# A change to a kernel

A Trainium2 kernel in Tile. Each change is traced through the code before it is run; then its result is given, and at the end why.

## The inputs

From the reference program:

~~~python
D_MODEL = 1024
BATCH = 1
SEQ = 1024
DEPTH = 1
HEAD_DIM = 64
GRID_W = 64
NA_HEADS = 8
NA_KH = 8
NA_KW = 16
DIL_CONFIGS = ((128, 1), (512, 4), (2048, 16))
DIL_HEADS_PER_GROUP = 4
DIL_HEADS = DIL_HEADS_PER_GROUP * len(DIL_CONFIGS)
DIL_QBLOCK = 64
ROT_DIM = HEAD_DIM // 4
ROPE_THETA = 500000.0
D_FF = -(-8 * D_MODEL // (3 * 256)) * 256
EPS = 1e-6
NEG_INF = -1e30
WA = NA_HEADS * HEAD_DIM
WB = DIL_HEADS * HEAD_DIM
WB_OUT = DIL_HEADS_PER_GROUP * HEAD_DIM
W_IN = 3 * WA + 3 * WB + 2 * D_MODEL
kernel_name = "hybrid_natten_dilated_gated_encoder"
f32 = jnp.float32
_drawn_inputs = setup_inputs
def setup_inputs(seed: int = 0) -> dict:
    key = jax.random.key(seed)
    ks = jax.random.split(key, 20)
    nrm = lambda k, shape, scale: jax.random.normal(k, shape, f32) * scale
    d = D_MODEL
    return {
        "x": nrm(ks[0], (BATCH, SEQ, d), 1.0),
        "c": nrm(ks[1], (BATCH, d), 1.0),
        "w_ada": nrm(ks[2], (DEPTH, d, 6 * d), 0.5 * d ** -0.5),
        "b_ada": nrm(ks[3], (DEPTH, 6 * d), 0.02),
        "g_norm1": 1.0 + nrm(ks[4], (DEPTH, d), 0.05),
        "g_norm2": 1.0 + nrm(ks[5], (DEPTH, d), 0.05),
        "w_in": nrm(ks[6], (DEPTH, d, W_IN), d ** -0.5),
        "b_gate": nrm(ks[7], (DEPTH, 2 * d), 0.02),
        "g_qa": 1.0 + nrm(ks[8], (DEPTH, HEAD_DIM), 0.05),
        "g_ka": 1.0 + nrm(ks[9], (DEPTH, HEAD_DIM), 0.05),
        "g_qb": 1.0 + nrm(ks[10], (DEPTH, HEAD_DIM), 0.05),
        "g_kb": 1.0 + nrm(ks[11], (DEPTH, HEAD_DIM), 0.05),
        "rpb": nrm(ks[12], (DEPTH, NA_HEADS, 2 * NA_KH - 1, 2 * NA_KW - 1), 0.1),
        "w_proj_a": nrm(ks[13], (DEPTH, WA, d), WA ** -0.5),
        "w_proj_b": nrm(ks[14], (DEPTH, WB_OUT, d), WB_OUT ** -0.5),
        "w_o": nrm(ks[15], (DEPTH, d, d), d ** -0.5),
        "w_ffn_in": nrm(ks[16], (DEPTH, d, 2 * D_FF), d ** -0.5),
        "w_ffn_out": nrm(ks[17], (DEPTH, D_FF, d), D_FF ** -0.5),
    }
def setup_inputs(seed=0):
    import zlib
    import numpy as np
    out = dict(_drawn_inputs(seed))
    spreads = {}
    factors = {'b_ada': 3.36,
     'g_norm1': 8.0,
     'g_norm2': 3.757,
     'b_gate': 8.0,
     'g_qa': 8.0,
     'g_ka': 8.0,
     'g_qb': 8.0,
     'g_kb': 8.0,
     'rpb': 8.0}
    for name, (base, spread) in spreads.items():
        noise = np.random.default_rng([zlib.crc32(name.encode()), seed]).standard_normal(out[name].shape)
        drawn = base * np.exp(spread * noise) if base else spread * noise
        out[name] = __import__('jax').numpy.asarray(drawn.astype(out[name].dtype))
    for name, factor in factors.items():
        out[name] = (out[name] * factor).astype(out[name].dtype)
    return out
~~~

## The kernel

This version passes the check below. Parts that the changes do not touch are left out, as marked.

~~~python
from contextlib import ExitStack
import numpy as np
import concourse.bass as bass
import concourse.tile as tile
from concourse import mybir
from concourse.masks import make_identity
from concourse._compat import with_exitstack
F32 = mybir.dt.float32
F32R = mybir.dt.float32r
AF = mybir.ActivationFunctionType
ALU = mybir.AluOpType
S = 1024
D = 1024
KT = 8
FF = 2816
FT = 22
HT = 11
EPS = 1e-6
NEG = -1e30
NRAW, NHL = 6, 10
NC, NE, HELD = 7, 13, 6
EARLY = tuple(i for k in range(6) for i in (k, k + HT))
EBANK = ("vv", "ds", "ds", "vv", "ds", "tt", "ds", "vv", "ds", "tt", "ds", "vv")
LATE = (3, 4, 5, 6, 7)
MORD = (3, 4, 5, 6, 7, 2, 0, 1)
MSIG = {0: ((2, 0), (2, 1)), 1: ((0, 0), (0, 1)), 2: ((1, 0), (1, 1))}
MKEEP = {3: 3, 4: 4, 5: 5, 6: 6, 7: 7}
MSLOT = {4: 2, 5: 0, 6: 1}
NLAND = 22
W2C = {0: (0,), 1: (1,), 2: (2, 3), 3: (4,), 4: (5,), 5: (6, 7), 6: (8,), 7: (9,), 8: (10,)}
KFIRST, KLAST, OT = (3, 4, 2, 0, 5, 6, 1, 7), (2, 0, 1, 3, 4, 5, 6, 7), 3
PP, QT, AQ, AT, AV = 100, 0, 0, 0, 0
WARM = 40
XSQ = "avavaaaa"
XSC = "ddddvvvv"
XE = ("av", "vv", "aa", "aa", "vv", "aa", "va", "va")
@with_exitstack
def hybrid_layer(ctx: ExitStack, tc: tile.TileContext, x, colp, wada1, wada2, bada2, wqkv, wg, wpa, wpb,
                 wo, w1, w2, hgain, ropeg, rope, rbias, bmask, g2r, out):
    nc = tc.nc
    def pool(name, side, **kw):
        return tc.alloc_tile_pool(name=name, bufs=1, side=side, reuse_waits="tile", **kw)
# ... lines 43 to 45 left out
    ps = tc.alloc_tile_pool(name="ps", bufs=2, space=bass.MemoryType.PSUM)
# ... lines 47 to 54 left out
    x2_d = tc.dram_tile([S, D], F32, name="x2_d")
    w1_d = tc.dram_tile([2, 4, 128, 512], F32, name="w1_d")
    e_d = tc.dram_tile([6, 2, 128, 512], F32, name="e_d")
    def bank(tag):
        return ps.tile([128, 512], F32, tag=tag, name="ps_" + tag)
    nc.scalar.preload_act_table_set("natural_log_exp_and_others")
    cp = const.tile([128, 72], F32, name="cp")
# ... lines 62 to 65 left out
    hg = const.tile([128, 4], F32, name="hg")
    nc.sync.dma_start(hg, hgain)
    ident = const.tile([128, 128], F32, name="ident")
    make_identity(nc, ident)
    ones = const.tile([128, 1], F32, name="ones")
    nc.vector.memset(ones, 1.0)
    eps = const.tile([128, 1], F32, name="eps")
    nc.vector.memset(eps, EPS)
    for i in (0, 2):
        nc.vector.scalar_tensor_tensor(hg[:, i:i + 1], hg[:, i:i + 1], 0.125, hg[:, i + 1:i + 2],
                                       op0=ALU.mult, op1=ALU.mult)
    cact = const.tile([128, 8], F32, name="cact")
    nc.scalar.activation(cact, c_c, AF.Exp, scale=-1.0)
    nc.vector.tensor_scalar(cact, cact, 1.0, None, op0=ALU.add)
    nc.vector.reciprocal(cact, cact)
    nc.vector.tensor_mul(cact, cact, c_c)
    bg1 = const.tile([128, 8], F32, name="bg1")
    nc.vector.scalar_tensor_tensor(bg1, bsc1, 1.0, g1_c, op0=ALU.add, op1=ALU.mult)
    def fview(ap):
        return ap.bitcast(F32)
    def wload(src, n):
        raw = wp.tile([128, 512], F32, tag="raw", bufs=NRAW, name="raw")
        nc.sync.dma_start(raw[:, :n], src)
        return raw[:, :n]
    def wsplit(r, eng=None):
        n = r.shape[1]
        hi = wp.tile([128, 512], F32R, tag="hi", bufs=NHL, name="whi")
        lo = wp.tile([128, 512], F32R, tag="lo", bufs=NHL, name="wlo")
        nc.scalar.activation(hi[:, :n], r, AF.Copy)
        (eng or nc.gpsimd).tensor_sub(lo[:, :n], r, fview(hi[:, :n]))
        return hi, lo
    def wslot(src, n):
        return wsplit(wload(src, n))
    def rstd(p, n, width, ss, tag):
        v = p.tile([128, width], F32, tag="rv", bufs=3, name="rv")
        y = p.tile([128, width], F32, tag="ry", bufs=3, name="ry")
        z = p.tile([128, width], F32, tag="rz", bufs=3, name="rz")
        nc.scalar.activation(y, ss, AF.Ln, scale=1.0 / n, bias=eps)
        nc.vector.tensor_scalar(v, ss, 1.0 / n, EPS, op0=ALU.mult, op1=ALU.add)
        nc.scalar.activation(y, y, AF.Exp, scale=-0.5)
        nc.vector.tensor_mul(z, y, v)
        nc.vector.scalar_tensor_tensor(z, z, -0.5, y, op0=ALU.mult, op1=ALU.mult)
        nc.vector.scalar_tensor_tensor(y, z, 1.5, y, op0=ALU.add, op1=ALU.mult)
        return y
    PASS = ((0, 0), (0, 1), (1, 0))
    h1p = pool("h1", "left")
    hT = [h1p.tile([128, KT, S], F32R, name="hT0")]
# ... lines 113 to 115 left out
    c32 = ap_.tile([128, 256], F32, tag="sq", bufs=1, name="c32").rearrange("p (k n) -> p k n", k=8)
    nc.vector.memset(c32, 0.0)
    nc.vector.tensor_copy(c32[:, :, 0], cact)
    NBIG = 7
    def big(name, shape=None, dtype=F32):
        return ap_.tile(shape or wide, dtype, tag="big", bufs=NBIG, name=name)
    yT = [ap_.tile([128, 4, S], F32, tag="qk", bufs=2, name="yT") for _ in range(2)]
    land = [big("land") for _ in range(NBIG)]
    seq = [0]
    def landing():
        seq[0] += 1
        return land[(seq[0] - 1) % NBIG]
# ... lines 128 to 131 left out
    for t in range(8):
        xt = xp_.tile([128, S], F32, name=f"xt{t}")
# ... lines 134 to 136 left out
    def load_block(k):
        wblk[k] = [landing().rearrange("p (k n) -> p k n", k=4) for _ in range(2)]
        for hf in range(2):
            nc.sync.dma_start(wblk[k][hf], wada1[k, :, hf * 4:hf * 4 + 4, :])
    def unit_load(u, k):
        return wload(wqkv[u, :, k, :], 384)
    raw0 = []
    def start_load(k):
        if k < KT:
            load_block(k)
            raw0.append(unit_load(0, k))
# ... lines 148 to 153 left out
    def x_squares(t):
        p, i = divmod(t, 2)
        if i == 0:
            ss2[p] = ap_.tile([128, 2], F32, tag="ss2", bufs=2, name="ss2")
        acc, junk = ss2[p][:, i:i + 1], hT[0][:, t, :]
        if XSQ[t] == "a":
            nc.scalar.activation(junk, xts[t], AF.Square, accum_out=acc)
        else:
            nc.vector.tensor_tensor_reduce(junk, xts[t], xts[t], 1.0, 0.0, ALU.mult, ALU.add, acc)
    def x_rstd(p):
        v, y, z = (ap_.tile([128, 2], F32, tag=f"xs{i}", bufs=2, name=f"xs{i}") for i in range(3))
        nc.scalar.activation(y, ss2[p], AF.Ln, scale=1.0 / D, bias=eps)
        nc.vector.tensor_scalar(v, ss2[p], 1.0 / D, EPS, op0=ALU.mult, op1=ALU.add)
        nc.scalar.activation(y, y, AF.Exp, scale=-0.5)
        nc.vector.tensor_mul(z, y, v)
        nc.vector.scalar_tensor_tensor(z, z, -0.5, y, op0=ALU.mult, op1=ALU.mult)
        nc.vector.scalar_tensor_tensor(y, z, 1.5, y, op0=ALU.add, op1=ALU.mult)
        xr[p] = y
    def x_scale(t):
        r = xr[t // 2][:, t % 2:t % 2 + 1]
        if XSC[t] == "d":
            xd[t] = ap_.tile([128, 128], F32, tag="stg", bufs=3, name="xd")
            nc.vector.tensor_scalar(xd[t], ident, r, None, op0=ALU.mult)
        else:
            nc.vector.tensor_scalar(xts[t], xts[t], r, None, op0=ALU.mult)
    def x_turn(t):
        for g in range(2):
            pt = xp[t, g] = bank("dvs"[t % 3])
            for i in range(4):
                src, dst = xts[t][:, (g * 4 + i) * 128:(g * 4 + i + 1) * 128], pt[:, i * 128:(i + 1) * 128]
                if XSC[t] == "d":
                    nc.tensor.matmul(dst, src, xd[t], start=True, stop=True)
                else:
                    nc.tensor.transpose(dst, src, ident)
    def x_evac(t, gs=(0, 1)):
        for g in gs:
            dst = yT[g][:, :, t * 128:(t + 1) * 128]
            src = xp[t, g].rearrange("p (k q) -> p k q", k=4)
            if XE[t][g] == "v":
                nc.vector.tensor_copy(dst, src)
            else:
                nc.scalar.activation(dst, src, AF.Copy)
    UNITS = [(0, 0), (0, 1), (1, 0), (1, 1), (2, 0), (2, 1), (3, 0), (3, 1), (3, 2), (3, 3)]
    def tok(part, k, t):
        return hT[part][:, k, t * 128:(t + 1) * 128]
    rtab = []
    def rope_tab():
        cs = ap_.tile([128, 4, 64], F32, tag="qn", bufs=5, name="cs").rearrange("p h (a b) -> p (h a) b", b=32)
        nc.sync.dma_start(cs, rope)
        tb = ap_.tile([128, 8, 2, 2, 16], F32, tag="rtab", bufs=1, name="rtab")
        for qk in range(2):
            for f in range(2):
                nc.gpsimd.tensor_tensor(tb[:, :, f, qk, :], cs[:, :, f * 16:f * 16 + 16],
                                        rg[:, qk, f, None, :].to_broadcast([128, 8, 16]), op=ALU.mult)
        return tb
    rg = const.tile([128, 2, 2, 16], F32, name="rg")
    nc.sync.dma_start(rg, ropeg)
    bm = ap_.tile([128, 512], F32, tag="bm", bufs=1, name="bmask")
# ... lines 212 to 214 left out
    def ada_row(c):
        pm = bank("t")
        nc.tensor.matmul(pm[0:1, :], ones, ada_acc[c], start=True, stop=True)
        row = wp.tile([1, 512], F32, tag="raw", bufs=NRAW, name="row")
        br = wp.tile([1, 512], F32, tag="raw", bufs=NRAW, name="brow")
        nc.sync.dma_start(br, bada2[:, c * 512:(c + 1) * 512])
        nc.vector.tensor_add(row, pm[0:1, :], br)
        nc.sync.dma_start(mod_d[c * 512:(c + 1) * 512].rearrange("(o n) -> o n", o=1), row)
    def ada_step():
# ... lines 224 to 234 left out
        if kk == 0:
            ada_acc[c] = ap_.tile([128, 512], F32, tag="acc2", bufs=1, name="acc2")
# ... lines 237 to 242 left out
    def proj_chunk(U, t, k):
        if k == 0:
            U.pd[t] = bank("d" if U.u else "t")
        pd = U.pd[t]
        for i, (a, b) in enumerate(PASS):
            nc.tensor.matmul(pd[:, :384], tok(a, k, t), U.w[k][b][:, :384],
                             start=(k == 0 and i == 0), stop=(k == KT - 1 and i == 2))
    def urgent(off):
        def deco(f):
            def g(*a):
                with tc.high_priority(off):
                    return f(*a)
            return g
        return deco
    @urgent(PP)
    def proj_post(U, t):
        pd = U.pd[t]
        qn = ap_.tile([128, 4, 64], F32, tag="qn", bufs=5, name="qn")
        U.qn[t] = qn
        pq = pd[:, :256].rearrange("p (h d) -> p h d", h=4)
        sq = ap_.tile([128, 256], F32, tag="sq", bufs=1, name="sq")
        nc.scalar.activation(sq, pd[:, :256], AF.Square)
        nc.scalar.activation(qn, pq, AF.Copy)
        ss = ap_.tile([128, 4], F32, tag="ss4", bufs=2, name="ss4")
# ... lines 267 to 269 left out
        if U.kind < 3:
            ra = ap_.tile([128, 4, 16], F32, tag="ra", bufs=2, name="ra")
            rb = ap_.tile([128, 4, 16], F32, tag="rb", bufs=2, name="rb")
# ... lines 273 to 281 left out
        else:
            vs = ap_.tile([128, 128], F32, tag="vs", bufs=2, name="vs")
# ... lines 284 to 322 left out
        nc.vector.scalar_tensor_tensor(ql, qs, g, fview(qh), op0=ALU.mult, op1=ALU.subtract)
        nc.vector.tensor_sub(kl, ks, fview(kh))
    def new_unit(u, w):
        U = Unit()
# ... lines 327 to 330 left out
        qk = ap_.tile([128, 4, S], F32R, tag="qk", bufs=2, name="qk")
        U.qk = [qk[:, i, :] for i in range(4)]
        U.v = big("v", [128, 8, 128])
        if U.kind < 3:
            U.tab = rtab[0] if rtab else None
            U.st = ap_.tile([128, 9, 4], F32, tag="st", bufs=2, name="st")
# ... lines 337 to 345 left out
    def unit_items(U):
        o = u_d[U.kind * 2 + U.pair] if U.kind < 3 else o_d[U.pair]
        res = []
        def add(slot, item, q0, nq, kb0, nkb, masks, dst):
            I = Item()
            I.U, I.item, I.q0, I.nq, I.kb0, I.nkb, I.masks, I.dst = U, item, q0, nq, kb0, nkb, masks, dst
            I.P, I.PT, I.last = [None, None], [None, None], False
            res.append((slot, I))
# ... lines 354 to 380 left out
    def at_scores(I):
        U, nq = I.U, I.nq
        nk = I.nkb * 128
        I.pS = [bank("s") for _ in range(2)]
        for i, (a, b) in enumerate(PASS):
            for h in range(2):
                hs = slice(h * 64, h * 64 + 64)
                nc.tensor.matmul(I.pS[h][:nq, :nk], U.qk[a][hs, I.q0:I.q0 + nq],
                                 U.qk[2 + b][hs, I.kb0 * 128:I.kb0 * 128 + nk], start=(i == 0), stop=(i == 2))
    @urgent(AQ)
    def at_qk(I, h):
# ... lines 392 to 394 left out
        P = I.P[h] = ap_.tile([128, 384], F32, tag="p", bufs=4, name="P")
        if U.kind < 3:
            nm, sm = U.st[:nq, I.item, h:h + 1], U.st[:nq, I.item, 2 + h:3 + h]
        else:
            sx = ap_.tile([128, 3], F32, tag="sx", bufs=4, name="sx")
# ... lines 400 to 406 left out
    def at_turn(I, h):
        nq, nkb = I.nq, I.nkb
        P = I.P[h]
        pt = bank("t")
        for i in range(nkb):
            nc.tensor.transpose(pt[:, i * 128:i * 128 + nq], P[:nq, i * 128:(i + 1) * 128], ident[:nq, :nq])
        PT = I.PT[h] = ap_.tile([128, 3, 128], F32, tag="pT", bufs=3, name="PT")
        src = pt.rearrange("p (b q) -> p b q", q=128)[:, :nkb, :nq]
        if h:
            nc.vector.tensor_copy(PT[:, :nkb, :nq], src)
        else:
            nc.scalar.activation(PT[:, :nkb, :nq], src, AF.Copy)
    @urgent(AV)
    def at_pv(I):
# ... lines 421 to 427 left out
        st = ap_.tile([128, 128], F32, tag="stg", bufs=3, name="stg")
# ... lines 429 to 448 left out
    def combine_stats():
        sa = ap_.tile([128, 8, 3, 2, 4], F32, tag="sa", bufs=1, name="sa")
        nc.sync.dma_start(sa.rearrange("p t g a c -> p t (g a c)"), stat_d.rearrange("(t p) c -> p t c", p=128))
        nM = ap_.tile([128, 8, 2, 2], F32, tag="nM", bufs=1, name="nM")
        fe = ap_.tile([128, 3, 8, 2, 2], F32, tag="fe", bufs=1, name="fe")
        tw = ap_.tile([128, 8, 2, 2], F32, tag="tw", bufs=1, name="tw")
        tot = ap_.tile([128, 8, 2, 2], F32, tag="tot", bufs=1, name="tot")
        nm = [sa[:, :, g, :, 0:2] for g in range(3)]
        sm = [sa[:, :, g, :, 2:4] for g in range(3)]
        nc.vector.tensor_tensor(nM, nm[0], nm[1], op=ALU.min)
        nc.vector.tensor_tensor(nM, nM, nm[2], op=ALU.min)
# ... lines 460 to 470 left out
    def combine_prep(i):
        pr, g, hf = i // 6, (i % 6) // 2, i % 2
        if g == 0 and hf == 0:
            cb["acc"] = big("oacc")
        ut = wp.tile([128, 512], F32, tag="raw", bufs=NRAW, name="ut")
# ... lines 476 to 487 left out
        fb = wp.tile([128, 4, 2, 64], F32, tag="raw", bufs=NRAW, name="fb")
        for hd in range(2):
            nc.vector.tensor_copy(fb[:, :, hd, :], cb["fe"][:, g, hf * 4:hf * 4 + 4, pr, hd, None]
                                  .to_broadcast([128, 4, 64]))
        cb[i] = (fb, ut, uv, cb["acc"])
    def combine_step(i):
        pr, g, hf = i // 6, (i % 6) // 2, i % 2
        fb, ut, uv, acc = cb[i]
        pf = bank("t")
        for j in range(4):
            nc.tensor.transpose(pf[:, j * 128:(j + 1) * 128], fb[:, j].rearrange("p h d -> p (h d)"), ident)
        acc = acc[:, hf * 512:hf * 512 + 512]
        n = 1 if g == 0 else (4 if g == 1 else 8)
        def v(z):
            return z if g == 0 else z.rearrange("p (i r) -> p i r", r=n)
        if g == 0:
            nc.vector.tensor_mul(acc, ut, pf)
        else:
            nc.vector.tensor_mul(v(pf), uv, v(pf))
            nc.vector.tensor_add(acc, acc, pf)
        if g == 2 and hf == 1:
            nc.sync.dma_start(o_d[4 + pr], cb[i][3])
    bm2 = bm[:, 384:512]
    def mm_set(pb, wsl, src, ksrc, n, ntot, done, hs):
        for j in range(n):
            for i, (a, b) in enumerate(PASS):
                nc.tensor.matmul(pb, wsl[a][:, j * 128:(j + 1) * 128], src[b][:, ksrc + j, hs],
                                 start=(done == 0 and j == 0 and i == 0),
                                 stop=(done + j == ntot - 1 and i == 2))
    NPRE = 11
    def gate_w(i, br):
        if (i, br) not in gw:
            gw[i, br] = [wslot(wg[i, :, 8 * br + 4 * j:8 * br + 4 * j + 4, :], 512) for j in range(2)]
    def gate_pre(n):
        i, br, hf = n // 4, (n // 2) % 2, n % 2
        hs = slice(hf * 512, hf * 512 + 512)
        st = {}
        def chunk(k):
# ... lines 526 to 528 left out
            j, kk = divmod(k, 4)
            for q, (a, b) in enumerate(PASS):
                nc.tensor.matmul(st["p"], gw[i, br][j][a][:, kk * 128:(kk + 1) * 128], hT[b][:, k, hs],
                                 start=(k == 0 and q == 0), stop=(k == 7 and q == 2))
            if k == 7:
                if hf == 0:
# ... lines 535 to 544 left out
    U = new_unit(0, w0)
    units.append(U)
    rowk = {}
    def ada_rows(k):
        if k >= KT:
            return
        pa = bank("t")
        for kk in range(8):
            j = 32 * (kk % 4)
            nc.tensor.matmul(pa[j:j + 32, :256], c32[:, kk, :], wblk[k][kk // 4][:, kk % 4, :],
                             start=(kk < 4), stop=(kk >= 4))
        start_load(k + 3)
        def copy():
            rowk[k] = ap_.tile([128, 384], F32, tag="p", bufs=4, name="rowk")[:, :256]
            nc.scalar.activation(rowk[k], pa[:, :256], AF.Copy)
        rowk[k] = copy
    sck = {}
    def ada_turn(k):
        ps_m = sck[k] = bank("t")
        for i in range(2):
            nc.tensor.matmul(ps_m[:, i:i + 1], rowk[k][:, i * 128:i * 128 + 128], ones, start=True, stop=True)
    def ada_cols(k):
        ps_m = sck[k]
        sc = sck[k] = ap_.tile([128, 2], F32, tag="sc", bufs=3, name="sc")
        nc.vector.scalar_tensor_tensor(sc[:, 0:1], ps_m[:, 0:1], g1_c[:, k:k + 1], bg1[:, k:k + 1],
                                       op0=ALU.mult, op1=ALU.add)
        nc.vector.tensor_add(sc[:, 1:2], ps_m[:, 1:2], bsh1[:, k:k + 1])
    def h_y(k):
        sc = sck[k]
        for hf in range(2):
            y = yT[k // 4][:, k % 4, hf * 512:hf * 512 + 512]
            nc.vector.tensor_scalar(y, y, sc[:, 0:1], sc[:, 1:2], op0=ALU.mult, op1=ALU.add)
    def h_parts(k):
        for hf in range(2):
            nc.scalar.activation(hT[0][:, k, hf * 512:hf * 512 + 512], yT[k // 4][:, k % 4, hf * 512:hf * 512 + 512],
                                 AF.Copy)
        for hf in range(2):
            hs = slice(hf * 512, hf * 512 + 512)
            nc.vector.tensor_sub(hT[1][:, k, hs], yT[k // 4][:, k % 4, hs], fview(hT[0][:, k, hs]))
        w0.append(wsplit(raw0[k], nc.vector))
    def start_chunk(k, ts):
        for t in ts:
            for i, (a, b) in enumerate(PASS):
                nc.tensor.matmul(U.pd[t][:, :384], tok(a, k, t), U.w[k][b][:, :384],
                                 start=(k == 0 and i == 0), stop=(k == KT - 1 and i == 2))
    x_squares(0)
    x_squares(1)
    x_rstd(0)
    x_scale(0)
# ... lines 594 to 621 left out
    ada_rows(0)
    rowk[0]()
    x_turn(6)
    ada_turn(0)
    ada_rows(1)
    x_evac(4)
    x_turn(7)
    ada_cols(0)
    xp_.release()
    h1l = pool("h1l", "left")
    hT.append(h1l.tile([128, KT, S], F32R, name="hT1"))
    x_evac(5)
    rowk[1]()
    x_evac(6)
    x_evac(7)
    ada_turn(1)
    ada_rows(2)
    h_y(0)
    h_parts(0)
    ada_cols(1)
    rowk[2]()
    h_y(1)
    h_parts(1)
    for tg, t in zip(["d", "d", "s", "s", "v", "v"], range(6)):
        U.pd[t] = bank(tg)
    for k in range(KT):
        start_chunk(k, (0, 1, 2))
        if k + 2 < KT:
            ada_turn(k + 2)
            ada_cols(k + 2)
            h_y(k + 2)
        if k + 3 < KT:
            ada_rows(k + 3)
            rowk[k + 3]()
        if k + 2 < KT:
            h_parts(k + 2)
        start_chunk(k, (3, 4, 5))
        if k == 4:
            rtab.append(rope_tab())
            U.tab = rtab[0]
    region.close()
    for t in range(6):
        proj_post(U, t)
    cur, prev, done = [], [], []
    raws = {}
    nextw = {}
    for n in range(6, 92):
        u, t = divmod(n, 8)
        if u < 10:
            if t == 0:
                units.append(new_unit(u, [nextw[u, k] for k in range(KT)]))
            U = units[u]
# ... lines 674 to 678 left out
        if u + 1 < 10:
            for k in ([0, 1, 2, 3, 4, 5, 6, 7] if n == 6 else [t] if u else []):
                raws[u + 1, k] = unit_load(u + 1, k)
            if t == 6:
                for k in range(2):
                    nextw[u + 1, k] = wsplit(raws[u + 1, k])
        if t == 2 and 1 <= u <= 10:
            for slot, I in unit_items(units[u - 1]):
                ready.setdefault(8 * u + 2 + slot, []).append(I)
# ... lines 688 to 693 left out
        def chunk():
            if chunks:
                chunks.pop(0)()
                k = 8 - len(chunks)
                if t == 7 and u + 1 < 10 and k < 8 and k >= 2:
                    nextw[u + 1, k] = wsplit(raws[u + 1, k], nc.vector if k % 2 else None)
        turns = [(units[0], tt) for tt in {8: (0, 1), 9: (2, 3), 10: (4,), 11: (5,), 12: (6,), 13: (7,)}.get(n, ())]
        if 10 <= n <= 81:
            turns.append((units[(n - 2) // 8], (n - 2) % 8))
# ... lines 703 to 709 left out
        for I in cur:
# ... lines 711 to 713 left out
        for I in done:
# ... lines 715 to 717 left out
        for I in prev:
# ... lines 719 to 723 left out
        chunk()
        if n >= 8 and (t != 7 or u > 8) and ada_state["i"] < 65:
            ada_step()
        if 1 <= ci < 13:
# ... lines 728 to 737 left out
    def sig_tile(i, br):
        z = sgp.tile(wide, F32, tag="sg", bufs=10, name="sg")
        for hf in range(2):
            sig.setdefault((i, br, hf), z[:, hf * 512:hf * 512 + 512])
# ... lines 742 to 744 left out
    sig[2, 1, 1] = sgp.tile([128, 512], F32, name="s2")
    lnd = pool("land", "right")
    def gates(i, br):
        gate_w(i, br)
        for hf in range(2):
            hs = slice(hf * 512, hf * 512 + 512)
            if i * 4 + br * 2 + hf < NPRE:
                continue
            pb = bank("ds"[br])
            for j in range(2):
                mm_set(pb, gw[i, br][j], hT, 4 * j, 4, 8, 4 * j, hs)
            nc.scalar.activation(sig[i, br, hf], pb, AF.Sigmoid, bias=bg_c[:, 8 * br + i:8 * br + i + 1])
    def sig_load(i, br, hf):
        if i * 4 + br * 2 + hf < NPRE:
            hs = slice(hf * 512, hf * 512 + 512)
            nc.sync.dma_start(sig[i, br, hf], sig_d[i, br][:, hs])
            nc.scalar.activation(sig[i, br, hf], sig[i, br, hf], AF.Sigmoid)
    mw = {}
    def merge_w(i):
        if i not in mw:
            mw[i] = wslot(wpa[i], 512), wslot(wpb[i], 256)
# ... lines 766 to 768 left out
        for hf in range(2):
# ... lines 770 to 779 left out
    def o_split():
        for pr in (4, 5, 0, 1, 2, 3):
            for hf in range(2):
                hs = slice(hf * 512, hf * 512 + 512)
                raw = wp.tile([128, 512], F32, tag="raw", bufs=NRAW, name="raw")
                nc.sync.dma_start(raw, o_d[pr][:, hs])
                hi, lo = oT[0][:, pr, hs], oT[1][:, pr, hs]
                if pr < 4:
                    hi, lo = (z[:, pr].rearrange("p (r w) -> p w r", r=16)[:, 32 * hf:32 * hf + 32] for z in oT)
                    raw = raw.rearrange("p (w r) -> p w r", r=16)
                nc.scalar.activation(hi, raw, AF.Copy)
                (nc.gpsimd if hf else nc.vector).tensor_sub(lo, raw, fview(hi))
    def w2_combos(k):
        b = {}
        for r in range(2):
            for c in range(2):
                b[r, c] = lnd.tile([128, 512], F32, tag="l", bufs=NLAND, name="l")
                nc.sync.dma_start(b[r, c], w2[(k + HT * r) * 128:(k + HT * r + 1) * 128, c * 512:c * 512 + 512])
        t1, t3, t2, t4 = b[0, 0], b[0, 1], b[1, 1], b[1, 0]
        nc.gpsimd.tensor_sub(t1, b[0, 1], b[0, 0])
        nc.vector.tensor_sub(t3, b[1, 1], b[0, 1])
        nc.gpsimd.tensor_sub(t2, b[1, 1], t1)
        nc.vector.tensor_sub(t4, b[1, 0], t2)
        for n, z in enumerate((t1, t2, t3, t4)):
            nc.sync.dma_start(w2_d[n, k], z)
    def w1_combos(n, j):
        r = [lnd.tile([128, 512], F32, tag="l", bufs=NLAND, name="l") for _ in range(4)]
        for q in range(4):
            nc.sync.dma_start(r[q], w1[j, :, 4 * q:4 * q + 4, :])
        nc.vector.tensor_add(r[3], r[2], r[3])
        nc.gpsimd.tensor_sub(r[2], r[0], r[2])
        nc.vector.tensor_sub(r[0], r[3], r[0])
        nc.gpsimd.tensor_sub(r[1], r[1], r[0])
        for q, z in enumerate((r[3], r[0], r[2], r[1])):
            nc.sync.dma_start(w1_d[n, q], z)
    wow = {}
    def wo_raw(hf, k):
        return wload(wo[k * 128:(k + 1) * 128, hf * 512:hf * 512 + 512], 512)
    def wo_keep(k):
        hi, lo = (sgp.tile(wide, F32R, tag="sg", bufs=10, name="wr") for _ in range(2))
        for hf in range(2):
            hs = slice(hf * 512, hf * 512 + 512)
            raw = wo_raw(hf, k)
            nc.scalar.activation(hi[:, hs], raw, AF.Copy)
            nc.gpsimd.tensor_sub(lo[:, hs], raw, fview(hi[:, hs]))
            wow[hf, k] = hi[:, hs], lo[:, hs]
    def wo_slot(k):
        for hf in range(2):
            wow[hf, k] = wsplit(wo_raw(hf, k), nc.vector if hf else None)
    GS = [(2, 1)] + [(i, br) for i in LATE for br in range(2)]
    for n, z in enumerate(GS):
        for y in GS[n:n + 3]:
            gate_w(*y)
        gates(*z)
        for k in W2C.get(n, ()):
            w2_combos(k)
        if n in (3, 6):
            w1_combos(n // 6, EARLY[n // 6])
        if n == max(W2C):
            lnd.release()
            op_ = pool("o", "right")
            oT = [op_.tile([128, 6, S], F32R, name=f"oT{i}") for i in range(2)]
# ... lines 842 to 845 left out
    h2T = [h2p.tile([128, KT, S], F32R, name=f"h2T{i}") for i in range(2)]
    for n, i in enumerate(MORD):
        for z in MORD[n:n + 2]:
            merge_w(z)
        merge(i)
        for z in MSIG.get(n, ()):
            sig_tile(*z)
            for hf in range(2):
# ... lines 854 to 861 left out
    wop = pool("wo", "right")
    tmp = pool("tm", "right")
    rows = {}
    for nm, off in (("gt1", 0), ("sc2", 2048), ("sh2", 1024)):
        rows[nm] = wop.tile(wide, F32, name=nm)
        nc.sync.dma_start(rows[nm], mod_d[off:off + 1024].rearrange("(o n) -> o n", o=1).to_broadcast([128, 1024]))
    g2row = tmp.tile(wide, F32, tag="tm", bufs=4, name="g2row")
    nc.sync.dma_start(g2row, g2r.to_broadcast([128, 1024]))
    nc.vector.scalar_tensor_tensor(rows["sc2"], rows["sc2"], 1.0, g2row, op0=ALU.add, op1=ALU.mult)
    tc.keep_in_program_order(nc.scalar.preload_act_table_set("natural_log_exp_and_others"))
    pend = {}
    def o_post(t, pbs):
        xt = wop.tile(wide, F32, tag="x", bufs=3, name="xt")
        nc.sync.dma_start(xt, x[t * 128:(t + 1) * 128, :])
        tm = tmp.tile(wide, F32, tag="tm", bufs=4, name="tm")
        ss2 = wop.tile([128, 2], F32, tag="ss2", bufs=3, name="ss2")
        ss = wop.tile([128, 1], F32, tag="ss", bufs=3, name="ss")
        for hf in range(2):
            hs = slice(hf * 512, hf * 512 + 512)
            nc.vector.tensor_mul(tm[:, hs], pbs[hf], rows["gt1"][:, hs])
        for hf in range(2):
            hs = slice(hf * 512, hf * 512 + 512)
            nc.vector.tensor_add(xt[:, hs], xt[:, hs], tm[:, hs])
            nc.scalar.activation(tm[:, hs], xt[:, hs], AF.Square, accum_out=ss2[:, hf:hf + 1])
        nc.sync.dma_start(x2_d[t * 128:(t + 1) * 128, :], xt)
        nc.vector.tensor_add(ss, ss2[:, 0:1], ss2[:, 1:2])
        r = rstd(wop, D, 1, ss, "x2")
        nc.vector.scalar_tensor_tensor(tm, xt, r, rows["sc2"], op0=ALU.mult, op1=ALU.mult)
        nc.gpsimd.tensor_add(tm, tm, rows["sh2"])
        pend[t] = tm
    def o_turn(t):
        tm = pend.pop(t)
        for g in range(2):
            pt = bank("t")
            for i in range(4):
                k = g * 4 + i
                nc.tensor.transpose(pt[:, i * 128:(i + 1) * 128], tm[:, k * 128:(k + 1) * 128], ident)
            hi = h2T[0][:, g * 4:g * 4 + 4, t * 128:(t + 1) * 128]
            lo = h2T[1][:, g * 4:g * 4 + 4, t * 128:(t + 1) * 128]
            src = pt.rearrange("p (k q) -> p k q", k=4)
            nc.scalar.activation(hi, src, AF.Copy)
            nc.vector.tensor_sub(lo, src, fview(hi))
    for t in range(8):
        pbs = [bank("dsv"[t % 3]) for _ in range(2)]
        ko = KFIRST if t == 0 else (KLAST if t == 7 else range(KT))
        for n, k in enumerate(ko):
            for hf in range(2):
                for a, b in PASS:
                    nc.tensor.matmul(pbs[hf], h2T[a][:, k, t * 128:(t + 1) * 128], wow[hf, k][b],
                                     start=(n == 0 and (a, b) == PASS[0]), stop=(n == KT - 1 and (a, b) == PASS[2]))
            if n == OT and t > 1:
                o_turn(t - 2)
        o_post(t, pbs)
    wj = {}
    gt = {}
    def silu_up(j, hf, a, up):
        sg = gt[j, hf] = half_tile("e", NE)
        nc.scalar.activation(sg, a, AF.Sigmoid)
        nc.vector.tensor_mul(sg, sg, a)
        nc.gpsimd.tensor_mul(sg, sg, up)
        r, k = divmod(j, HT)
        n = {(0, 0): 0, (1, 0): 1, (1, 1): 2}.get((r, hf))
        if n is not None:
            nc.sync.dma_start(ga_d[n, k], sg)
        if r == 1 and hf == 1:
            a11, a21, a12, a22 = (gt[z] for z in ((k, 0), (k, 1), (j, 0), (j, 1)))
            nc.gpsimd.tensor_add(a22, a21, a22)
            nc.gpsimd.tensor_sub(a21, a11, a21)
            nc.gpsimd.tensor_sub(a11, a22, a11)
            nc.vector.tensor_sub(a12, a12, a11)
            for n, z in enumerate((a22, a11, a21, a12)):
                nc.sync.dma_start(ga_d[3 + n, k], z)
    def blk(k, c):
        return [z[:, 4 * k:4 * k + 4, 512 * c:512 * c + 512] for z in h2T]
    def half_tile(tag, bufs):
        return (ep if tag == "e" else cpl).tile([128, 512], F32, tag=tag, bufs=bufs, name=tag)
    def t_columns(n):
        def cols(k, c):
            return [z[:, 4 * k:4 * k + 4, 512 * c + 128 * n:512 * c + 128 * n + 128] for z in h2T]
        y = {}
        for i, kc in enumerate(((0, 1), (0, 0), (1, 1), (1, 0))):
            y[kc] = half_tile("c", NC).rearrange("p (k q) -> p k q", k=4)
            hi, lo = cols(*kc)
            (nc.gpsimd if i % 2 else nc.vector).tensor_add(y[kc], fview(hi), fview(lo))
        y11, y12, y21, y22 = y[0, 0], y[0, 1], y[1, 0], y[1, 1]
        nc.vector.tensor_sub(y11, y12, y11)
        nc.vector.tensor_sub(y12, y22, y12)
        nc.vector.tensor_sub(y22, y22, y11)
        nc.gpsimd.tensor_sub(y21, y21, y22)
        for i, z in enumerate((y11, y22, y12, y21)):
            hi, lo = (t[:, :, 128 * n:128 * n + 128] for t in tb[i])
            nc.scalar.activation(hi, z, AF.Copy)
            (nc.gpsimd if i == 3 else nc.vector).tensor_sub(lo, z, fview(hi))
    nprod = [0]
    def prod_bank(tag=None):
        nprod[0] += 1
        return bank(tag or "tvds"[nprod[0] % 4])
    def prod_k(pb, w, b, k):
        for i, (p, q) in enumerate(PASS):
            nc.tensor.matmul(pb, w[p][:, k * 128:(k + 1) * 128], b[q][:, k],
                             start=(k == 0 and i == 0), stop=(k == 3 and i == 2))
    def prod(w, b, tag=None):
        pb = prod_bank(tag)
        for k in range(4):
            prod_k(pb, w, b, k)
        return pb
    def first_weights(j):
        for q, nm in ((0, "w11"), (1, "w12")):
            wj[j, nm] = wslot(w1[j, :, 4 * q:4 * q + 4, :], 512)
    def late_weights(j):
        if j in EARLY[:2]:
            n = EARLY.index(j)
            wj[j, "x2"] = wslot(w1_d[n, 1], 512)
            wj[j, "x3"] = wsplit(wload(w1_d[n, 2], 512), nc.vector)
            wj[j, "x1"] = wslot(w1_d[n, 0], 512)
            wj[j, "w22"] = wsplit(wload(w1[j, :, 12:16, :], 512), nc.vector)
            wj[j, "x4"] = wslot(w1_d[n, 3], 512)
            return
        r = {q: wload(w1[j, :, 4 * q:4 * q + 4, :], 512) for q in (0, 2, 3, 1)}
        s1, s2 = (wp.tile([128, 512], F32, tag="raw", bufs=NRAW, name="ws") for _ in range(2))
        nc.vector.tensor_add(s1, r[2], r[3])
        nc.vector.tensor_sub(s2, s1, r[0])
        if j not in EARLY:
            wj[j, "w11"] = wsplit(r[0])
        wj[j, "x2"] = wsplit(s2, nc.vector)
        if j not in EARLY:
            wj[j, "w12"] = wsplit(r[1])
        s3, s4 = r[2], s2
        nc.gpsimd.tensor_sub(s3, r[0], s3)
        wj[j, "x3"] = wsplit(s3, nc.vector)
        wj[j, "x1"] = wsplit(s1)
        wj[j, "w22"] = wsplit(r[3])
        nc.gpsimd.tensor_sub(s4, r[1], s4)
        wj[j, "x4"] = wsplit(s4, nc.vector)
    cs = {}
    def first_prods(j, tags=(None, None)):
        wj[j, "p"] = prod(wj[j, "w11"], blk(0, 0), tags[0]), prod(wj[j, "w12"], blk(1, 0), tags[1])
    def first_out(j):
        p1, p2 = wj[j, "p"]
        away = j in EARLY[HELD:]
        c11, c12 = cs[j] = [half_tile(*(("c", NC) if away else ("e", NE))) for _ in range(2)]
        nc.scalar.activation(c12, p1, AF.Copy)
        nc.vector.tensor_add(c11, c12, p2)
        if away:
            for n, z in enumerate(cs.pop(j)):
                nc.sync.dma_start(e_d[EARLY.index(j) - HELD, n], z)
    def first_back(j):
        cs[j] = [half_tile("e", NE) for _ in range(2)]
        for n, z in enumerate(cs[j]):
            nc.sync.dma_start(z, e_d[EARLY.index(j) - HELD, n])
    MIX = ("x2", 1), ("x3", 2), ("x1", 0), ("w22", 3)
    def pair_out(j):
        c11, c12 = cs[j]
        p = (prod(wj[j, nm], tb[n]) for nm, n in MIX)
        nc.vector.tensor_add(c12, c12, next(p))
        c21 = half_tile("c", NC)
        c22 = half_tile("c", NC)
        nc.vector.tensor_add(c21, c12, next(p))
        p5 = next(p)
        nc.vector.tensor_add(c22, c21, p5)
        nc.vector.tensor_add(c12, c12, p5)
        nc.vector.tensor_add(c21, c21, next(p))
        silu_up(j, 0, c11, c21)
        p3 = prod(wj[j, "x4"], blk(1, 1))
        nc.vector.tensor_add(c12, c12, p3)
        silu_up(j, 1, c12, c22)
    for j in EARLY[:4]:
        first_weights(j)
    for n in range(3):
        first_prods(EARLY[n], EBANK[n])
        if n != 1:
            o_turn(6 + n // 2)
    tmp.release()
    wop.release()
    sgp.release()
    ep = pool("e", "right")
    tps, tb = [], [blk(0, 1)]
    for n in range(1, 4):
        tps.append(pool(f"t{n}", "right"))
        tb.append([tps[-1].tile([128, 4, 512], F32R, name=f"t{n}{i}") for i in range(2)])
        if n == 1:
            cpl = pool("c", "right")
            tps.append(cpl)
    for n, j in enumerate(EARLY):
        if n > 3:
            first_weights(j)
        if n > 2:
            first_prods(j, EBANK[n])
        first_out(j)
        if 1 < n < 6:
            t_columns(n - 2)
    for j in EARLY[:2]:
        late_weights(j)
    for j in EARLY + tuple(i for k in range(len(EARLY) // 2, HT) for i in (k, k + HT)):
        if j not in EARLY[:2]:
            late_weights(j)
        if j in EARLY[HELD:]:
            first_back(j)
        elif j not in cs:
            first_prods(j)
            first_out(j)
        pair_out(j)
    for p in tps[::-1] + [ep]:
# ... lines 1065 to 1067 left out
    gt2 = fp.tile(wide, F32, name="gt2")
    nc.sync.dma_start(gt2, mod_d[3072:4096].rearrange("(o n) -> o n", o=1).to_broadcast([128, 1024]))
    def w2blk(r, c, k):
        return w2[(k + HT * r) * 128:(k + HT * r + 1) * 128, c * 512:c * 512 + 512]
    PRODS = ((0, lambda k: w2blk(0, 0, k)), (4, lambda k: w2_d[1, k]), (1, lambda k: w2blk(1, 0, k)),
             (5, lambda k: w2_d[2, k]), (3, lambda k: w2_d[0, k]), (2, lambda k: w2_d[3, k]),
             (6, lambda k: w2blk(1, 1, k)))
    LASTK = 3
    def operands(n, k):
        a, b = wload(ga_d[PRODS[n][0], k], 512), wload(PRODS[n][1](k), 512)
        return wsplit(a, nc.vector), wsplit(b, nc.vector if k == HT - 1 or (n == 6 and k > 4) else None)
    def blocks(name):
        return [fp.tile([128, 512], F32, name=f"{name}{m}") for m in range(4)]
    def prod2(n):
        pb = [bank(("ds", "vt")[n % 2][m // 2]) for m in range(4)]
        last = LASTK if n == 6 else 0
        def mm(k, m, o):
            for i, (a, b) in enumerate(PASS):
                nc.tensor.matmul(pb[m], o[0][a][:, m * 128:(m + 1) * 128], o[1][b],
                                 start=(k == 0 and i == 0), stop=(k == HT - 1 and i == 2))
        for k in range(HT - last):
            o = operands(n, k)
# ... lines 1090 to 1092 left out
        for m in range(4):
            for k in ops:
                mm(k, m, ops[k])
        return pb
    def finish(rh, c, z, last=None):
        cs = slice(c * 512, c * 512 + 512)
        for m in range(4):
            t = rh * 4 + m
            xt = fp.tile([128, 512], F32, tag="x2", bufs=4, name="x2")
            nc.sync.dma_start(xt, x2_d[t * 128:(t + 1) * 128, cs])
            nc.vector.tensor_mul(z[m], z[m], gt2[:, cs])
            nc.gpsimd.tensor_add(z[m], z[m], xt)
            if last is None:
                nc.sync.dma_start(out[t * 128:(t + 1) * 128, cs], z[m])
    c11, c12, c21, c22 = (blocks(z) for z in ("c11", "c12", "c21", "c22"))
    p1 = prod2(0)
    for m in range(4):
        nc.scalar.activation(c11[m], p1[m], AF.Copy)
    p6 = prod2(1)
    for m in range(4):
        nc.vector.tensor_add(c12[m], c11[m], p6[m])
    p2 = prod2(2)
    for m in range(4):
        nc.vector.tensor_add(c11[m], c11[m], p2[m])
    finish(0, 0, c11)
    p7 = prod2(3)
    for m in range(4):
        nc.vector.tensor_add(c21[m], c12[m], p7[m])
    p5 = prod2(4)
    for m in range(4):
        nc.vector.tensor_add(c22[m], c21[m], p5[m])
        nc.vector.tensor_add(c12[m], c12[m], p5[m])
    finish(1, 1, c22)
    p4 = prod2(5)
    for m in range(4):
        nc.vector.tensor_add(c21[m], c21[m], p4[m])
    finish(1, 0, c21)
    finish(0, 1, c12, True)
    p3 = prod2(6)
    for m in range(4):
        tm = fp.tile([128, 512], F32, tag="tm", bufs=4, name="tmf")
        nc.vector.tensor_mul(tm, p3[m], gt2[:, 512:])
        nc.vector.tensor_add(tm, tm, c12[m])
        nc.sync.dma_start(out[m * 128:(m + 1) * 128, 512:], tm)
    fp.release()
    ps.release()
    wp.release()
    const.release()
_INS = ["x", "colp", "wada1", "wada2", "bada2", "wqkv", "wg", "wpa", "wpb", "wo", "w1", "w2", "hgain", "ropeg",
        "rope", "rbias", "bmask", "g2r"]
_OUTS = [((1, 1024, 1024), "float32")]
def _tables():
    f = np.float32
    p = np.arange(128)
    t = np.arange(8)
    pos = t[None, :] * 128 + p[:, None]
    inv = np.power(500000.0, -(np.arange(8) * 2.0) / 16).astype(f)
    ang = (pos.astype(f)[..., None] * inv).astype(f).astype(np.float64)
    c, s = np.cos(ang).astype(f), np.sin(ang).astype(f)
    rope = np.concatenate([c, c, -s, s], -1)
    bm = np.full((128, 512), NEG, f)
    col = np.arange(384)
    bm[:, :384][np.abs(col[None, :] - p[:, None] - 128) <= 64] = 0.0
    bm[:, 384:][(p[:, None] % 2) == (p[None, :] % 2)] = 0.0
    qr, qc, kr, kc = p[:, None] % 16, p[:, None] // 16, p[None, :] % 16, p[None, :] // 16
# ... lines 1158 to 1168 left out
def kernel(**inputs):
# ... lines 1170 to 1175 left out
    def cols(a):
        return a.reshape(-1, 128).T
    def panels(w, n):
        k = w.shape[0] // 128
        return w.reshape(k, 128, -1, n).transpose(2, 1, 0, 3)
# ... lines 1181 to 1201 left out
    w1 = v["w_ffn_in"][0]
# ... lines 1203 to 1216 left out
    for name in _INS:
        z = np.ascontiguousarray(a[name])
        arrays[f"in_{name}_dram"] = z
        args.append(nc.dram_tensor(f"in_{name}_dram", z.shape, _mybir.dt.from_np(z.dtype), kind="ExternalInput").ap())
    for i, (shape, dtype) in enumerate(_OUTS):
        args.append(nc.dram_tensor(f"out_{i}_dram", shape, _mybir.dt.from_np(np.dtype(dtype)),
# ... lines 1223 to 1228 left out
~~~

## The check

Each version is built for the chip and then run in the instruction-level simulator with its race detector on. The run must end, and the outputs must be finite and agree with the reference within bounds. A version can fail by a data race, a semaphore race, a deadlock, NaN or inf, wrong values, a read of memory that it has not written, or a refusal by the build. The simulator fills memory that was never written with NaN and refuses most reads of bytes that still belong to an earlier tile. Tile gives a tile its slot at its first write; tiles of one tag take their slots in the order in which the code first writes them, while other ready work may be reordered; a deadlock over slots is found when the kernel is built.

## Change 1, to the kernel above

~~~diff
--- before.py
+++ after.py
@@ -20,7 +20,7 @@
 NRAW, NHL = 6, 10
 NC, NE, HELD = 7, 13, 6
 EARLY = tuple(i for k in range(6) for i in (k, k + HT))
-EBANK = ("vv", "ds", "ds", "vv", "ds", "tt", "ds", "vv", "ds", "tt", "ds", "vv")
+AHEAD, OTURN = 6, {1: 6, 5: 7}
 LATE = (3, 4, 5, 6, 7)
 MORD = (3, 4, 5, 6, 7, 2, 0, 1)
 MSIG = {0: ((2, 0), (2, 1)), 1: ((0, 0), (0, 1)), 2: ((1, 0), (1, 1))}
@@ -569,18 +569,18 @@
         nc.vector.scalar_tensor_tensor(sc[:, 0:1], ps_m[:, 0:1], g1_c[:, k:k + 1], bg1[:, k:k + 1],
                                        op0=ALU.mult, op1=ALU.add)
         nc.vector.tensor_add(sc[:, 1:2], ps_m[:, 1:2], bsh1[:, k:k + 1])
-    def h_y(k):
-        sc = sck[k]
-        for hf in range(2):
+    def h_y(k, hfs=(0, 1)):
+        for hf in hfs:
             y = yT[k // 4][:, k % 4, hf * 512:hf * 512 + 512]
-            nc.vector.tensor_scalar(y, y, sc[:, 0:1], sc[:, 1:2], op0=ALU.mult, op1=ALU.add)
-    def h_parts(k):
-        for hf in range(2):
-            nc.scalar.activation(hT[0][:, k, hf * 512:hf * 512 + 512], yT[k // 4][:, k % 4, hf * 512:hf * 512 + 512],
-                                 AF.Copy)
-        for hf in range(2):
+            nc.vector.tensor_scalar(y, y, sck[k][:, 0:1], sck[k][:, 1:2], op0=ALU.mult, op1=ALU.add)
+    def h_parts(k, hfs=(0, 1)):
+        for hf in hfs:
+            hs = slice(hf * 512, hf * 512 + 512)
+            nc.scalar.activation(hT[0][:, k, hs], yT[k // 4][:, k % 4, hs], AF.Copy)
+        for hf in hfs:
             hs = slice(hf * 512, hf * 512 + 512)
             nc.vector.tensor_sub(hT[1][:, k, hs], yT[k // 4][:, k % 4, hs], fview(hT[0][:, k, hs]))
+    def w_parts(k):
         w0.append(wsplit(raw0[k], nc.vector))
     def start_chunk(k, ts):
         for t in ts:
@@ -631,16 +631,20 @@
     h1l = pool("h1l", "left")
     hT.append(h1l.tile([128, KT, S], F32R, name="hT1"))
     x_evac(5)
+    h_y(0, (0,))
+    w_parts(0)
+    h_parts(0, (0,))
     rowk[1]()
     x_evac(6)
     x_evac(7)
     ada_turn(1)
     ada_rows(2)
-    h_y(0)
-    h_parts(0)
+    h_y(0, (1,))
+    rowk[2]()
+    h_parts(0, (1,))
     ada_cols(1)
-    rowk[2]()
     h_y(1)
+    w_parts(1)
     h_parts(1)
     for tg, t in zip(["d", "d", "s", "s", "v", "v"], range(6)):
         U.pd[t] = bank(tg)
@@ -654,6 +658,7 @@
             ada_rows(k + 3)
             rowk[k + 3]()
         if k + 2 < KT:
+            w_parts(k + 2)
             h_parts(k + 2)
         start_chunk(k, (3, 4, 5))
         if k == 4:
@@ -887,7 +892,7 @@
         nc.vector.tensor_add(ss, ss2[:, 0:1], ss2[:, 1:2])
         r = rstd(wop, D, 1, ss, "x2")
         nc.vector.scalar_tensor_tensor(tm, xt, r, rows["sc2"], op0=ALU.mult, op1=ALU.mult)
-        nc.gpsimd.tensor_add(tm, tm, rows["sh2"])
+        (nc.vector if t == 7 else nc.gpsimd).tensor_add(tm, tm, rows["sh2"])
         pend[t] = tm
     def o_turn(t):
         tm = pend.pop(t)
@@ -942,40 +947,35 @@
         for i, kc in enumerate(((0, 1), (0, 0), (1, 1), (1, 0))):
             y[kc] = half_tile("c", NC).rearrange("p (k q) -> p k q", k=4)
             hi, lo = cols(*kc)
-            (nc.gpsimd if i % 2 else nc.vector).tensor_add(y[kc], fview(hi), fview(lo))
+            nc.vector.tensor_add(y[kc], fview(hi), fview(lo))
         y11, y12, y21, y22 = y[0, 0], y[0, 1], y[1, 0], y[1, 1]
         nc.vector.tensor_sub(y11, y12, y11)
         nc.vector.tensor_sub(y12, y22, y12)
         nc.vector.tensor_sub(y22, y22, y11)
-        nc.gpsimd.tensor_sub(y21, y21, y22)
+        nc.vector.tensor_sub(y21, y21, y22)
         for i, z in enumerate((y11, y22, y12, y21)):
             hi, lo = (t[:, :, 128 * n:128 * n + 128] for t in tb[i])
             nc.scalar.activation(hi, z, AF.Copy)
-            (nc.gpsimd if i == 3 else nc.vector).tensor_sub(lo, z, fview(hi))
-    nprod = [0]
+            nc.vector.tensor_sub(lo, z, fview(hi))
+    nprod = [-1]
     def prod_bank(tag=None):
         nprod[0] += 1
         return bank(tag or "tvds"[nprod[0] % 4])
-    def prod_k(pb, w, b, k):
-        for i, (p, q) in enumerate(PASS):
-            nc.tensor.matmul(pb, w[p][:, k * 128:(k + 1) * 128], b[q][:, k],
-                             start=(k == 0 and i == 0), stop=(k == 3 and i == 2))
     def prod(w, b, tag=None):
         pb = prod_bank(tag)
         for k in range(4):
-            prod_k(pb, w, b, k)
+            for i, (p, q) in enumerate(PASS):
+                nc.tensor.matmul(pb, w[p][:, k * 128:(k + 1) * 128], b[q][:, k],
+                                 start=(k == 0 and i == 0), stop=(k == 3 and i == 2))
         return pb
-    def first_weights(j):
-        for q, nm in ((0, "w11"), (1, "w12")):
-            wj[j, nm] = wslot(w1[j, :, 4 * q:4 * q + 4, :], 512)
+    def first_weights(j, q, eng=None):
+        wj[j, f"w1{q + 1}"] = wsplit(wload(w1[j, :, 4 * q:4 * q + 4, :], 512), eng)
     def late_weights(j):
         if j in EARLY[:2]:
             n = EARLY.index(j)
-            wj[j, "x2"] = wslot(w1_d[n, 1], 512)
-            wj[j, "x3"] = wsplit(wload(w1_d[n, 2], 512), nc.vector)
-            wj[j, "x1"] = wslot(w1_d[n, 0], 512)
-            wj[j, "w22"] = wsplit(wload(w1[j, :, 12:16, :], 512), nc.vector)
-            wj[j, "x4"] = wslot(w1_d[n, 3], 512)
+            for nm, src in (("x2", w1_d[n, 1]), ("x3", w1_d[n, 2]), ("x1", w1_d[n, 0]), ("w22", w1[j, :, 12:16, :]),
+                            ("x4", w1_d[n, 3])):
+                wj[j, nm] = wsplit(wload(src, 512), nc.vector if n == 0 or nm in ("x3", "w22") else None)
             return
         r = {q: wload(w1[j, :, 4 * q:4 * q + 4, :], 512) for q in (0, 2, 3, 1)}
         s1, s2 = (wp.tile([128, 512], F32, tag="raw", bufs=NRAW, name="ws") for _ in range(2))
@@ -994,15 +994,29 @@
         nc.gpsimd.tensor_sub(s4, r[1], s4)
         wj[j, "x4"] = wsplit(s4, nc.vector)
     cs = {}
-    def first_prods(j, tags=(None, None)):
-        wj[j, "p"] = prod(wj[j, "w11"], blk(0, 0), tags[0]), prod(wj[j, "w12"], blk(1, 0), tags[1])
+    def first_prods(j):
+        wj[j, "p"] = prod(wj[j, "w11"], blk(0, 0)), prod(wj[j, "w12"], blk(1, 0))
     def first_out(j):
         p1, p2 = wj[j, "p"]
-        away = j in EARLY[HELD:]
-        c11, c12 = cs[j] = [half_tile(*(("c", NC) if away else ("e", NE))) for _ in range(2)]
+        c11, c12 = cs[j] = [half_tile("e", NE) for _ in range(2)]
         nc.scalar.activation(c12, p1, AF.Copy)
         nc.vector.tensor_add(c11, c12, p2)
-        if away:
+    nearly = [0]
+    def early(j, q):
+        nearly[0] += 1
+        p = prod(wj[j, f"w1{q + 1}"], blk(q, 0), "vvddss"[(nearly[0] - 1) % 6])
+        if q == 0:
+            wj[j, "p"] = p
+        else:
+            early_out(j, 1, p)
+    def early_out(j, q, p):
+        c = half_tile(*(("c", NC) if j in EARLY[HELD:] else ("e", NE)))
+        if q == 0:
+            nc.scalar.activation(c, p, AF.Copy)
+        else:
+            nc.vector.tensor_add(c, cs[j][0], p)
+        cs[j] = [c] + cs.get(j, [])
+        if q == 1 and j in EARLY[HELD:]:
             for n, z in enumerate(cs.pop(j)):
                 nc.sync.dma_start(e_d[EARLY.index(j) - HELD, n], z)
     def first_back(j):
@@ -1025,12 +1039,14 @@
         p3 = prod(wj[j, "x4"], blk(1, 1))
         nc.vector.tensor_add(c12, c12, p3)
         silu_up(j, 1, c12, c22)
-    for j in EARLY[:4]:
-        first_weights(j)
-    for n in range(3):
-        first_prods(EARLY[n], EBANK[n])
-        if n != 1:
-            o_turn(6 + n // 2)
+    for j in EARLY[:AHEAD]:
+        first_weights(j, 0)
+    for j in EARLY[:10 - AHEAD]:
+        first_weights(j, 1)
+    for n, j in enumerate(EARLY[:AHEAD]):
+        early(j, 0)
+        if n in OTURN:
+            o_turn(OTURN[n])
     tmp.release()
     wop.release()
     sgp.release()
@@ -1042,14 +1058,20 @@
         if n == 1:
             cpl = pool("c", "right")
             tps.append(cpl)
+    for j in EARLY[:AHEAD]:
+        early_out(j, 0, wj[j, "p"])
     for n, j in enumerate(EARLY):
-        if n > 3:
-            first_weights(j)
-        if n > 2:
-            first_prods(j, EBANK[n])
-        first_out(j)
-        if 1 < n < 6:
-            t_columns(n - 2)
+        m = n + AHEAD
+        if m < len(EARLY):
+            first_weights(EARLY[m], 0, nc.vector)
+        if n >= 10 - AHEAD:
+            first_weights(j, 1, nc.vector)
+        early(j, 1)
+        if m < len(EARLY):
+            early(EARLY[m], 0)
+            early_out(EARLY[m], 0, wj[EARLY[m], "p"])
+        if 0 < n < 5:
+            t_columns(n - 1)
     for j in EARLY[:2]:
         late_weights(j)
     for j in EARLY + tuple(i for k in range(len(EARLY) // 2, HT) for i in (k, k + HT)):
~~~

### Trace

1. Hunks in order.
- Constants: `EBANK` goes; `AHEAD, OTURN = 6, {1: 6, 5: 7}` come.
- `h_y`, `h_parts` take halves `hfs`; `wsplit(raw0[k])` moves to `w_parts` (tags "hi", "lo", list `w0`).
- Prologue: half 0 of k=0 moves before `x_evac(6)`; `rowk[2]()` moves before `ada_cols(1)` (PSUM tag "t", `yT`, `hT`).
- Start loop: `w_parts(k + 2)` added.
- `o_post`: last add on VectorE for t=7.
- `t_columns`: all adds and subtractions on VectorE; `nprod` starts at -1; `prod_k` inlined; `first_weights` per q; `late_weights` engines.
- `first_out` only tag "e"; new `early`, `early_out` (PSUM v, d, s; tags "c", "e"; `e_d`).
- Before the releases: six q=0 weights, four q=1 weights, six q=0 products, `o_turn(6)`, `o_turn(7)`.
- After them: six `early_out(j, 0)`, a new main loop, `t_columns(n - 1)`.

2. Moved half of `h_y(0)`. Half 0 covers columns 0:512 of `yT[0][:, 0]`, tokens of t=0..3; `x_evac(4)` and `x_evac(5)` stand before it, and the old `h_y(0)` needed t=0..3 from the left-out lines 594 to 621 with no evacuation of them printed later. Half 1 needs t=4..7 and follows `x_evac(7)`. `sck[0]` is the `sc` tile after `ada_cols(0)`; `sck[1]` is a bank until `ada_cols(1)`, and `h_y(1)` follows that. `hT[1]` is appended before `h_parts(0, (0,))`. `raw0[0]` exists since `ada_rows(0)` already calls `start_load(3)`. `w0` is appended in order 0, 1, then k+2 before `start_chunk(k + 2)`. No read precedes its writer.

3. Tag "t", `bufs=2`. First writes: pa0 (A), ps_m0 (B), pa1 (A), ps_m1 (B), pa2 (A), ps_m2 (B), assuming `x_turn` keeps to "dvs". ps_m1 needs `ada_cols(0)`; pa2 needs `rowk[1]()`; both come earlier. `rowk[2]()` reads pa2 only, so standing before `ada_cols(1)` adds no cycle. Tag "p" has four slots for `rowk`.

4. Engine changes. `tm`, `rows["sh2"]`, `y[kc]`, `hi`, `lo` are SBUF, all from partition 0, so VectorE takes them; `nc.vector.tensor_sub` into F32R `lo` is the form of `wsplit(r, nc.vector)`. `early_out` reads PSUM with ScalarE (q=0) or VectorE with one PSUM input `p` (q=1); the Trainium skill's page "PSUM — Partial Sum Buffer" allows one PSUM tensor input on VectorE and none on GpSimd, and no GpSimd line touches a bank.

5. Values. EARLY = (0, 11, 1, 12, 2, 13, 3, 14, 4, 15, 5, 16). q=0 gives `cs[j] = [c12]` with c12 = p1; q=1 gives c11 = `cs[j][0]` + p2 and `cs[j] = [c11, c12]`, the order `pair_out` unpacks and `e_d[.., n]` stores. For E[6..11] q=0 runs at n=m-6, q=1 at n=m. `blk(0, 0)` is k 0:4, columns 0:512, tokens t=0..3, turned by `o_turn(0..3)` inside the loop (`o_turn(t - 2)` for t=2..7 covers 0..5). `blk(1, 0)` also columns 0:512. `t_columns` reads columns 512:1024 too, after `o_turn(7)`. n=1..4 gives `t_columns(0..3)`, the same four. Weight names "w11", "w12" match `f"w1{q + 1}"`; q=1 is loaded for E[0..3] first and E[4..11] at n≥4; q=0 for E[6..11] at n=0..5.

6. PSUM before the releases. In the Wo loop t=6 takes d,d and t=7 takes s,s. Six products take v,v,d,d,s,s, two slots each, freed by `o_post(5)`, `o_post(6)`, `o_post(7)`. `o_turn` uses "t". They are held until `early_out(j, 0)`, whose tiles are in `ep`, allocated after `tmp`, `wop`, `sgp` release. Does that release wait on something behind a held bank? `tmp` needs `o_turn(7)`, issued at n=5 after the sixth product, on "t" only; `sgp` readers are Wo matmuls. Nothing needs v, d or s again before the copies. In the main loop `nearly` runs on v,v,d,d,s,s, and each product is read right after it.

7. Tags "hi"/"lo", `NHL = 10`. 6 + 4 = 10 tiles before any product; all wait at most on Wo weights, whose matmuls come earlier. The six q=0 products free six. n=0: one new tile, freed in the same trip; at most four q=1 plus one live. n≥4 adds one more that is used at once. The GpSimd `lo` writes precede `o_turn`, and `o_post` adds on GpSimd are earlier in code. The count stays within ten.

8. Tag "e", `NE = 13`. E[0..5] give six c12 and six c11 = 12 tiles, as before; non-EARLY `first_out` takes 2 as before. The later phase is unchanged.

9. Tag "c", `NC = 7`. Old: c11, c12 of away j were stored at once, so `t_columns` (at n=2..5, before any away j) had 4 of 7. New: `early_out(EARLY[m], 0)` writes a "c" tile at trip n=m-6 that lives until q=1 at trip m.
- n=0: c(E6) written; live 1.
- n=1: c(E7); live 2; `t_columns(0)` 4 tiles; 6.
- n=2: c(E8); live 3; `t_columns(1)` 4 tiles; 7, which fits once the earlier four are released.
- n=3: c(E9); live 4; `t_columns(2)` needs 4 more; 8.

10. Must the four y tiles be live together? Order of first writes: y12, y11, y22, y21. y12 is read by `tensor_sub(y12, y22, y12)` and by the closing copy; y22 by `tensor_sub(y21, y21, y22)`, which needs y21. y11 and y12 could in principle finish without y21: y11 = y12 − y11, y12 = y22 − y12, y22 −= y11, then copy and `lo` for y11. If the scheduler runs those ahead of the blocked fourth write, y11 is released and y21 takes its slot. So n=3 resolves only by reordering.

11. n=4: c(E10); live 5; two slots are left for `t_columns(3)`. y12 and y11 take them. y12 is released only after `tensor_sub(y12, y22, y12)`; y11 only after `tensor_sub(y22, y22, y11)`. Both need y22, which needs a third slot. Can a held tile go? c(E6) is released after q=1 for E6 at n=6 reads it in `tensor_add(c, cs[j][0], p)` and after its DMA to `e_d`. That add first writes a new "c" tile, and tiles of one tag are first written in code order, so it comes after y22, y21 and c(E11). The same holds for E7..E10. y22 waits for a slot; every holder waits on y22. The cycle does not depend on the schedule.

12. Remainder: even without step 11, n=6 has six held plus one new = 7, which would fit. `nprod = [-1]` starts the rotation at "t"; in `pair_out` each product is read promptly. `late_weights` keeps the same sources and names. SBUF pools keep their sizes.

13. Weighing. Values, operands and PSUM tags close. The riskiest place is tag "c": five held c12 tiles plus three y tiles needed together make 8 against `NC = 7` at `t_columns(3)`, and already at `t_columns(2)` if the scheduler does not run ahead. This is certain on every schedule and precedes any run. The forecast is a deadlock over slots found at build.

Verdict before the run: it deadlocks (chance of passing: 4 in 100).

### Result

The version deadlocked.

~~~text
DeadlockException: Deadlock detected!
Tile c_11748 (needed by I-11749, InstTensorTensor from kernel.py::950) is waiting for a slot of tag 'c' (without tag= or offset=, a tile's tag is its name) of pool 'c' (bufs=7); all of that tag's slots are held by c_11532, c_11568, c_11624, c_11680, c_11742, c_11744, c_11746.
Tile ps_s_11927 (needed by I-11928, InstMatmult from kernel.py::968) is waiting for a slot of tag 's' of pool 'ps' (bufs=2); all of that tag's slots are held by ps_s_11791, ps_s_11904.
Tile whi_12000 (needed by I-12002, InstActivation from kernel.py::94) is waiting for a slot of tag 'hi' of pool 'w' (bufs=10); all of that tag's slots are held by whi_11923, whi_11946, whi_11952, whi_11958, whi_11964, whi_11970, whi_11976, whi_11982, whi_11988, whi_11994.
Tile ws_12186 (needed by I-12188, InstTensorTensor from kernel.py::983) is waiting for a slot of tag 'raw' of pool 'w' (bufs=6); all of that tag's slots are held by raw_11998, raw_12177, raw_12179, raw_12181, raw_12183, ws_12185.
If the tiles on a line above must be live at the same time, raise bufs= for their tag or give some of them another tag.
  line 1246, in kernel: with _tile.TileContext(nc, schedule_with_timeline_sim=True) as tc:
~~~

## Trying a fix

Step 9's count for n=3 is what the build reports: c_11532, c_11568, c_11624, c_11680 match `E[6..9]` and c_11742, c_11744, c_11746 three y tiles; c_11748 is y21 at line 950, the eighth against seven. Reordering did not rescue it; step 11's n=4 needs nine.

~~~diff
--- before.py
+++ after.py
@@ -1011,13 +1011,17 @@
             early_out(j, 1, p)
     def early_out(j, q, p):
-        c = half_tile(*(("c", NC) if j in EARLY[HELD:] else ("e", NE)))
+        away = j in EARLY[HELD:]
+        c = half_tile(*(("c", NC) if away else ("e", NE)))
         if q == 0:
             nc.scalar.activation(c, p, AF.Copy)
+        elif away:
+            nc.sync.dma_start(c, e_d[EARLY.index(j) - HELD, 1])
+            nc.vector.tensor_add(c, c, p)
         else:
             nc.vector.tensor_add(c, cs[j][0], p)
-        cs[j] = [c] + cs.get(j, [])
-        if q == 1 and j in EARLY[HELD:]:
-            for n, z in enumerate(cs.pop(j)):
-                nc.sync.dma_start(e_d[EARLY.index(j) - HELD, n], z)
+        if away:
+            nc.sync.dma_start(e_d[EARLY.index(j) - HELD, 1 - q], c)
+        else:
+            cs[j] = [c] + cs.get(j, [])
     def first_back(j):
         cs[j] = [half_tile("e", NE) for _ in range(2)]
~~~

Each away c12 now leaves for `e_d` at once and is reloaded when q=1 needs it, so a "c" tile outlives no trip and `t_columns` finds four of seven slots. The lines for tags s, hi and raw look like queues behind this one. Tag "e" still peaks at 12 early tiles; no space is added. `e_d` keeps c11 at 0 and c12 at 1. The new write-then-read of `e_d` has `first_back`'s form. What remains is a fault this build error hid. Chance of passing: 86 in 100.

The patched version passed the check.

The run confirms that sending c12 to `e_d` at once breaks the cycle; it was not run on a chip. The patch cures the fault and keeps the six-ahead products, at six more loads that `early(j, 1)` waits for. "c_11746 three y tiles" is wrong. The y tiles of `t_columns(2)` follow c_11680, the tile of `EARLY[9]`, directly in the code and would be numbered from c_11682 on in steps of two. So c_11742 is the fifth away tile, `EARLY[10]`, c_11744 and c_11746 are y12 and y11, and c_11748 is y22 of `t_columns(3)`. The build therefore reports n=4 and not step 9's count for n=3. "Reordering did not rescue it" is false at n=3; n=4 needs eight, not nine.

## Why change 1 failed

The rule that decides the case comes from the check's description: tiles of one tag are first written in code order. At `t_columns(3)` y12 and y11 are freed only after subtractions that read y22. The five away tiles are freed only after a `tensor_add` that first writes a later "c" tile, so y22 waits on tiles that wait on it. Before the change `first_out` protected these lines: it wrote both "c" tiles of an away j and stored them at once, and the first away j came after the last call of `t_columns`.

On a chip. The build stops while the instructions are being ordered, so no program exists and nothing reaches a chip.

The trace in hindsight. Step 11 decided it, and it holds: five away tiles plus y12, y11 and y22 make 8 against 7. The build settles the doubt of steps 10 and 13: `t_columns(2)` got through, and the stop came at `t_columns(3)`. Step 2 rested on left-out lines 594 to 621 for the evacuation of t=0..3, and on a call of `start_load(0)` that is not printed for `raw0[0]`; the patched version keeps that prologue and passed.

To carry over. When a change moves the first write of a tile further ahead of its last read, count that tag's live tiles trip by trip against `bufs`, including helpers on the same tag that need several tiles together. Then check whether freeing a holder requires a later first write of the same tag.
